# A change to a kernel

A Trainium2 kernel in raw Bass. Each change is traced through the code before it is run; then its result is given, and at the end why.

## The inputs

From the reference program:

~~~python
D_MODEL = 1024
BATCH = 1
SEQ = 256
DEPTH = 2
PLE_DIM = 256
N_EVEN = (DEPTH + 1) // 2
N_ODD = DEPTH // 2
SSD_HEADS = 16
SSD_HEAD_DIM = 64
SSD_INNER = SSD_HEADS * SSD_HEAD_DIM
SSD_GROUPS = 2
SSD_HPG = SSD_HEADS // SSD_GROUPS
SSD_STATE = 128
SSD_CONV = 4
SSD_CHUNK = 128
SSD_XBC = SSD_INNER + 2 * SSD_GROUPS * SSD_STATE
SC_DIM = 1024
SC_CONV = 3
MIX_IN = SSD_INNER + SSD_XBC + SSD_HEADS + 3 * SC_DIM
MIX_OUT = SSD_INNER + SC_DIM
ATTN_HEADS = 16
ATTN_KV_HEADS = 4
ATTN_GROUP = ATTN_HEADS // ATTN_KV_HEADS
ATTN_HEAD_DIM = 64
WINDOW = 128
ATTN_BLOCK = 128
QKV_DIM = (ATTN_HEADS + 2 * ATTN_KV_HEADS) * ATTN_HEAD_DIM
D_FF = ((8 * D_MODEL + 3 * 256 - 1) // (3 * 256)) * 256
ALPHA = (2 * DEPTH) ** 0.25
BETA = (8 * DEPTH) ** -0.25
LN_EPS = 1e-5
RMS_EPS = 1e-5
DEPTH_2 = 1
CHUNK = 64
D_MIX = D_MODEL
HEAD_DIM = 64
D_RWKV = D_MIX // 2
D_SB = D_MIX - D_RWKV
H_RWKV = D_RWKV // HEAD_DIM
H_SB = D_SB // HEAD_DIM
DECAY_LORA = 64
ICLR_LORA = 64
VRES_LORA = 32
def setup_inputs(seed=0):
    out = dict(first_inputs(seed))
    for name, value in second_inputs(seed + 1).items():
        if name != "x":
            out[name + "_2"] = value
    for name, value in third_inputs(seed + 2).items():
        if name != "x":
            out[name + "_3"] = value
    return out
def setup_inputs(seed=0):
    import zlib
    import numpy as np
    out = dict(_drawn_inputs(seed))
    spreads = {}
    factors = {'ssd_conv_b': 6.449,
     'ssd_d': 3.119,
     'ssd_norm_w': 8.0,
     'b_qkv': 5.614,
     'attn_sinks': 8.0,
     'b_o': 3.273,
     'b_ple_gate': 6.59,
     'norm1_g_2': 5.566,
     'norm2_g_2': 18.833,
     'decay_up_2': 4.528,
     'iclr_a0_2': 7.187,
     'k_k_2': 53.048,
     'k_a_2': 3.154,
     'lnx_w_2': 64.0,
     'lnx_b_2': 64.0,
     'q_norm_g_2': 33.081,
     'k_norm_g_2': 45.304,
     'sb_out_g_2': 54.048,
     'router_b_2': 53.896,
     'exp_b1_2': 41.088,
     'exp_b2_2': 64.0,
     'b_ada_3': 4.96,
     'g_pre_3': 3.423,
     'g_post_3': 37.76,
     'g_q_lat_3': 24.439,
     'g_kv_lat_3': 16.622,
     'b_merge_3': 64.0}
    for name, (base, spread) in spreads.items():
        noise = np.random.default_rng([zlib.crc32(name.encode()), seed]).standard_normal(out[name].shape)
        drawn = base * np.exp(spread * noise) if base else spread * noise
        out[name] = jnp.asarray(drawn.astype(out[name].dtype))
    for name, factor in factors.items():
        out[name] = (out[name] * factor).astype(out[name].dtype)
    return out
~~~

## The kernel

This version passes the check below. Parts that the changes do not touch are left out, as marked.

~~~python
import numpy as np
from contextlib import ExitStack
import concourse.bass as bass
from concourse import mybir
F32 = mybir.dt.float32
I32 = mybir.dt.int32
BF16 = mybir.dt.bfloat16
U32 = mybir.dt.uint32
ALU = mybir.AluOpType
ACT = mybir.ActivationFunctionType
AX = mybir.AxisListType.X
P = 128
TOK = 256
NB = TOK // P
D = 1024
DT = D // P
DEPTH = 2
PANEL = 256
# ... lines 19 to 29 left out
HD = 64
# ... lines 31 to 36 left out
RMS_EPS = 1e-6
# ... lines 38 to 55 left out
    at, out = 0, {}
# ... lines 57 to 75 left out
        half = width // 2
# ... lines 77 to 93 left out
    return np.concatenate([np.asarray(m[n], np.float32).reshape(P, w) for n, w in MATRICES], axis=1)
# ... lines 95 to 109 left out
class Signal:
    def __init__(self, sem):
        self.sem, self.base, self.raised = sem, 0, 0
    def at(self, n):
        return self.base + n
# ... lines 115 to 119 left out
    def close(self, n):
        self.base += n
class Core:
    def __init__(self, nc, a, ctx):
# ... lines 124 to 130 left out
        self.ps = ctx.enter_context(nc.psum_tensor("ps", [P, 8, 512], F32))
        self.panel_loaded = [self.counter(f"panel_loaded{s}") for s in range(RING)]
        self.panel_used = self.counter("panel_used")
        self.first_done = self.counter("first_tile_done")
        self.act_evac = self.counter("act_evac")
        self.dve_evac = self.counter("dve_evac")
        self.const_loaded = self.counter("const_loaded")
        self.chain = {e: self.counter(f"{e}_chain") for e in ("pe", "act", "dve", "pool")}
        self.sem_a, self.sem_b, self.sem_c, self.sem_d, self.sem_e = (
            self.counter(n) for n in ("stage_in", "stage_mid", "stage_exp", "stage_mul", "stage_out"))
        self.sem_f, self.sem_g, self.sem_h = self.counter("stage_aux"), self.counter("stage_aux2"), self.counter("stage_end")
        self.shared = [self.counter(f"layer_signal{i}") for i in range(64)]
        self.junk = self.sb("junk", [P, 1])
        self.rstd, self.gain = self.sb("norm_rstd", [P, TOK]), self.sb("norm_gain", [P, DT])
# ... lines 145 to 150 left out
    def sb(self, name, shape, dt=F32):
        return self.ctx.enter_context(self.nc.sbuf_tensor(name, shape, dt))
# ... lines 153 to 155 left out
        at, n = self.v_at[name]
        return self.vec[0:parts, at + i:at + i + 1]
    def vs(self, name):
        at, n = self.v_at[name]
        return self.vec[:, at:at + n]
    def m(self, name, i=0, w=None):
        at, n = self.m_at[name]
        w = w or min(n, P)
        return self.mat[:, at + i * w:at + i * w + w]
# ... lines 165 to 168 left out
    def link(self, which, eng):
        sig = self.chain[which]
        def link(ins):
            sig.base += 1
            ins.then_inc(sig.sem, 1)
            eng.wait_ge(sig.sem, sig.base)
        return link
def next_panel(core, pe):
    i = core.turn
    slot = core.slot_of(i)
# ... lines 179 to 181 left out
def issue_panels(core, sp, upto):
    while core.issued < min(upto, len(core.stream)):
        i = core.issued
        name, j, k0, kn = core.stream[i]
        slot = core.slot_of(i)
# ... lines 187 to 189 left out
        sp.dma_start(core.ring[:, slot, 0:kn * PANEL], w).then_inc(core.panel_loaded[slot].sem, 16)
        core.issued += 1
class NormTail:
    def __init__(self, core, out, src, gain, shift):
        self.core, self.out, self.src, self.gain, self.shift_of = core, out, src, gain, shift
        self.scaled, self.ready = core.sem_g, core.sem_h
    def sums(self, pe):
# ... lines 197 to 199 left out
    def root(self, dve):
        pass
    def scale(self, dve):
# ... lines 203 to 205 left out
    def shift(self, act):
# ... lines 207 to 209 left out
    def wait(self, pe, k):
        pe.wait_ge(self.ready.sem, self.ready.at(k + 1))
    def close(self):
        self.scaled.close(DT)
        self.ready.close(DT)
# ... lines 215 to 223 left out
class Woven:
    def __init__(self, programs):
        self.waiting = [[program, 0] for program in programs]
        self.slot = 0
# ... lines 228 to 232 left out
    def rest(self):
        while any(entry[1] is not None for entry in self.waiting):
            self.advance()
class Weave:
    def __init__(self, pe=(), act=(), dve=(), pool=()):
# ... lines 238 to 244 stand in the diff
    sources, hooks = {p[0]: p[1] for p in parts}, {p[0]: p[2] for p in parts if len(p) > 2}
    mine = []
    i = core.used
    while i < len(core.stream) and (core.stream[i][0] in sources or core.stream[i][0].startswith("ada")):
        mine.append(i)
        i += 1
    assert mine, name
    own = [i for i in mine if core.stream[i][0] in sources]
    kt = {n: max([core.stream[i][2] + core.stream[i][3] for i in own if core.stream[i][0] == n]) for n in sources}
    pairs = list(dict.fromkeys(core.stream[i][0:2] for i in own))
# ... lines 255 to 267 left out
    bank_of, reused, user = {}, {}, {}
# ... lines 269 to 276 left out
    core.wait_tile = wait_tile
    def wait_product(eng, i):
        n = unit_of[last_panel[i // 2]]
        if i % 2 == 0:
            eng.wait_ge(core.first_done.sem, core.first_done.at(n + 1))
        else:
            eng.wait_ge(core.panel_used.sem, core.panel_used.at(last_panel[i // 2] + 1))
    core.wait_product = wait_product
    core.bank_of_tile = lambda i: bank_of[unit_of[last_panel[i // 2]], i % 2]
    def wait_bank(pe, n, c):
        if reused[n, c] is not None:
            n, c = reused[n, c]
            q, i = units[n]
            if fast[q]:
                pe.wait_ge(seven.combined.sem, seven.combined.at(fast_panels.index(i) + 1))
            else:
                wait_tile(pe, 2 * q + c)
    with core.block() as block:
# ... lines 295 to 300 left out
        def _(pe):
# ... lines 302 to 304 left out
            for i in own:
                panel, j, k0, kn = core.stream[i]
                turn, w = next_panel(core, pe)
                assert turn == i, (turn, i)
                last = k0 + kn == kt[panel]
# ... lines 310 to 312 left out
                if fast[q]:
                    half, f = kn // 2, fast_panels.index(i)
                    for product in seven.ORDER:
# ... lines 316 to 319 left out
                        seven.wait(pe, product, f, panel, j, k0)
# ... lines 321 to 343 left out
                for c in range(0 if fast[q] or both else 2):
# ... lines 345 to 347 left out
                    if raw is not None and t < raw.COUNT:
                        for m, k in enumerate(raw.ORDER):
                            raw.before(pe, t, m)
                            mm = pe.matmul(core.ps[:, bank_of[n, c], 0:raw.WIDTH], w[:, k * PANEL + c * P:k * PANEL + c * P + P], raw.moving(k),
                                           start=(m == 0), stop=(m == DT - 1))
                    for k in range(kn if raw is None or t >= raw.COUNT else 0):
                        if raw is not None and t == raw.COUNT:
                            raw.wait(pe, k)
                        if source is not None and i == mine[0] and c == 0:
# ... lines 357 to 364 stand in the diff
                        mm.then_inc(core.first_done.sem, 1)
                    if last:
                        woven.advance()
            woven.rest()
            assert core.turn > mine[-1]
        def evacuations(eng, which):
            link = core.link(which, eng)
            if raw is not None:
                {"act": raw.scalar, "dve": raw.vector}[which](eng)
            woven = weave.on(which, eng)
            for i, (e, take, after) in enumerate(tiles):
                q, c = i // 2, i % 2
                n = unit_of[last_panel[q]]
                if fast[q] and c == 0:
                    for panel in [panel for panel in own if pair_of[panel] == q]:
# ... lines 380 to 390 left out
                        eng.wait_ge(core.panel_used.sem, core.panel_used.at(panel + 1))
# ... lines 392 to 394 left out
                if e == which:
                    if fast[q]:
                        f = fast_panels.index(last_panel[q])
                        eng.wait_ge(seven.combined.sem, seven.combined.at(f + 1))
                        part = seven.tile(f, c)
                    else:
                        wait_product(eng, i)
                        part = core.ps[:, bank_of[n, c], 0:TOK]
                    take(eng, part).then_inc(evac[which].sem, 1)
# ... lines 404 to 438 left out
    core.used = mine[-1] + 1
# ... lines 440 to 446 left out
class SevenProducts:
# ... lines 448 to 453 left out
    def __init__(self, core, s, parts, signals):
        def sb(name, shape):
            return s.enter_context(core.nc.sbuf_tensor("seven_" + name, shape, F32))
        self.core, self.names, self.groups = core, tuple(parts), {}
        self.first_pair, self.moving_of, self.keepers = {}, {}, {}
        for name, (first, moving, keeper, groups) in parts.items():
# ... lines 460 to 463 left out
        self.stage, self.part = sb("stage", [P, 2, 2 * TOK]), sb("part", [P, 3 * P])
        self.second = sb("second", [P, P])
        self.summed, self.turned, self.copied, self.combined = signals
# ... lines 467 to 470 left out
    def wait(self, pe, product, f, name, j, k0):
        if product in self.SUMMED:
            pe.wait_ge(self.summed.sem, self.summed.at(4 * f + self.SUMMED[product]))
        if product in self.TURNED and j == self.first_pair[name]:
            pe.wait_ge(self.turned.sem, self.turned.at(4 * self.groups[name, k0] + self.TURNED[product]))
# ... lines 476 to 479 left out
        at = tile[0] * PANEL + tile[1] * P
# ... lines 481 to 486 left out
    def sums(self, pool, f, i, fast_panels):
        core, summed = self.core, self.summed
        slot, kn = core.slot_of(i), core.stream[i][3]
# ... lines 490 to 517 left out
    def combine_first(self, dve, link, n, one):
        part = self.part
# ... lines 520 to 526 left out
    def keep(self, dve, link, n, panel):
        name, j, k0, _ = panel
        dve.wait_ge(self.combined.sem, self.combined.at(n + 1))
        link(self.keepers[name](dve, j, k0, self.stage[:, n % 2, :].rearrange("p (t n) -> p t n", n=TOK)))
    def close(self, panels):
        self.summed.close(4 * panels)
        self.turned.close(4 * len(self.groups))
        self.copied.close(panels)
        self.combined.close(panels)
# ... lines 536 to 539 left out
        slot = 0
# ... lines 541 to 544 left out
def bcast(ap, shape):
    return ap.to_broadcast(shape)
def copy_tiles(core, dst, eng="act", func=None, bias=None, scale=1.0):
    def take(m):
        if eng == "dve":
            return lambda e, ps: e.tensor_copy(dst(m), ps)
        if bias is None:
            return lambda e, ps: e.activation(dst(m), ps, func or ACT.Copy, scale=scale)
        return lambda e, ps: e.activation(dst(m), ps, func or ACT.Identity, bias=bias(m), scale=scale)
    return take
class Loaded:
    def __init__(self, sig):
        self.sig = sig
    def wait(self, pe, k):
        if k == 0:
            pe.wait_ge(self.sig.sem, self.sig.at(16))
    def sums(self, pe):
# ... lines 562 to 564 left out
    def shift(self, act):
        pass
    def root(self, dve):
        pass
    def scale(self, dve):
        pass
    def close(self):
        pass
class RmsNorm(NormTail):
    def __init__(self, core, out, g, scale, shift):
        gs = core.gain
        super().__init__(core, out, core.x, lambda k: gs[:, k:k + 1], lambda k: shift[:, k:k + 1])
        self.g, self.one_less = g, scale
        self.squared, self.var, self.rooted, self.summed, self.inverse = core.sem_a, core.sem_b, core.sem_c, core.sem_d, core.sem_e
    def sums(self, pe):
        core = self.core
# ... lines 581 to 585 left out
        core = self.core
# ... lines 587 to 592 left out
        core = self.core
# ... lines 594 to 599 left out
    def close(self):
        super().close()
        self.squared.close(DT)
        for sig in (self.var, self.rooted, self.summed, self.inverse):
            sig.close(1)
def ssd_layer(core, run, s):
    nc, ps = core.nc, core.ps
    ident = core.m("ident")
    def sb(name, shape):
        return s.enter_context(nc.sbuf_tensor(name, shape, F32))
# ... lines 610 to 615 left out
    parts, part_of = (s.enter_context(nc.sbuf_tensor(name, [3 * 32, w], BF16)) for name, w in (("acs_parts", TOK), ("acs_select", 32)))
# ... lines 617 to 619 left out
    xd, sq, rstd = xbc, z, seg
# ... lines 621 to 627 left out
    def conv(link, dve, dst, src, w, n, bias=None):
# ... lines 629 to 636 left out
    tiles = []
    for t in range(XBC_T):
        def take(e, p_, t=t):
            if t >= 2:
                e.wait_ge(conv_done.sem, conv_done.at(t - 1))
            return e.activation(xbp[:, t % 2, 4:4 + TOK], p_, ACT.Copy)
# ... lines 643 to 648 left out
        def take(e, p_, t=t):
            e.wait_ge(core.act_evac.sem, core.act_evac.at(C0 + t + 1))
            return e.tensor_tensor(scp[:, t, 4:4 + TOK], scp[:, t, 4:4 + TOK], p_, ALU.mult)
        def after(e, link, wait_tile, t=t):
# ... lines 653 to 656 left out
        def take(e, p_, t=t):
            return e.tensor_tensor(y_sc[:, t, :], y_sc[:, t, :], p_, ALU.mult)
# ... lines 659 to 681 left out
        link = core.link("act", act)
# ... lines 683 to 703 left out
        link(dve.scalar_tensor_tensor(out=dt[:, :], in0=dt[:, :], scalar=0.0, in1=ab[:, :], op0=ALU.max, op1=ALU.add))
        link(dve.tensor_scalar(ab[:, :], dt[:, :], acc[:, 0:1], -1.0, ALU.mult, ALU.mult))
        for c in range(NB):
            link(dve.tensor_tensor_scan(acs[:, c * P:c * P + P], core.m("ones")[0:16, :],
                                        ab[:, c * P:c * P + P], 0.0, ALU.mult, ALU.add))
# ... lines 709 to 740 left out
        for n, src in enumerate([dt[:, 0:P], dt[:, P:2 * P], acs[:, 0:P], acs[:, P:2 * P], dte[:, :]]):
# ... lines 742 to 786 left out
        for part in range(3):
# ... lines 788 to 822 left out
        link = core.link("dve", dve)
# ... lines 824 to 913 left out
    def close():
        for sig, n in ((acs_split, 1), (x_loaded, 16), (dtw_loaded, 16), (vec_loaded, 16), (mat_loaded, 16), (core.sem_e, 1)):
            sig.close(n)
        for sig, n in zip(core.shared, (1, 1, 1, XBC_T, 3, 1, 1, NB, NB, 1, 1, 1, 1, 1, *(SSD_HEADS,) * 5, DT, DT, DT, 1, 1, 1, DT, 1, 1)):
            sig.close(n)
# ... lines 919 to 923 left out
        self.core, self.run, self.n, self.first, self.alpha, self.fill = core, run, n, first, alpha, fill
# ... lines 925 to 927 left out
        self.sem = dict(zip(names, (*core.shared[28:40], *core.shared[61:63])))
# ... lines 929 to 932 left out
    def wait(self, eng, name, i):
        sig = self.sem[name]
        before = self.added_before if name == "x_added_up" else self.n * self.each[name]
        eng.wait_ge(sig.sem, sig.at(before + i))
    def inc(self, name):
        return self.sem[name].sem, 1
# ... lines 939 to 941 left out
        def take(e, p):
            x = self.core.x[:, m, :]
            if m < 6 and self.alpha != 1.0 and not self.split:
                return e.scalar_tensor_tensor(out=x, in0=x, scalar=self.alpha, in1=p, op0=ALU.mult, op1=ALU.add)
            return e.tensor_tensor(x, x, p, ALU.add)
# ... lines 947 to 953 left out
        core, ps, x, sq, ones = self.core, self.core.ps, self.core.x, self.run.sq, self.core.m("ones")
# ... lines 955 to 987 left out
        core, x, sq = self.core, self.core.x, self.run.sq
# ... lines 989 to 1003 left out
        core, x, run = self.core, self.core.x, self.run
# ... lines 1005 to 1011 left out
        core, ps, x, run, rstd = self.core, self.core.ps, self.core.x, self.run, self.core.rstd
        link = core.link("dve", dve)
        def across(t, n):
            return bcast(t[:, :].unsqueeze(1), [P, n, TOK])
        summed = 4 if self.split else 5
# ... lines 1017 to 1031 left out
        link(dve.scalar_tensor_tensor(out=late, in0=late, scalar=self.alpha, in1=across(run.shift, 2), op0=ALU.mult, op1=ALU.add))
# ... lines 1033 to 1043 left out
        link(dve.scalar_tensor_tensor(out=run.shift[:, :], in0=run.offset[:, :], scalar=-1.0, in1=run.offset[:, :], op0=ALU.mult,
                                      op1=ALU.mult))
# ... lines 1046 to 1050 left out
            dve.tensor_tensor(part, part, across(run.offset, 4), ALU.add).then_inc(*self.inc("moved"))
# ... lines 1052 to 1062 left out
    def __init__(self, core, run, first):
        self.core, self.run, self.first = core, run, first
        self.squared, self.var, self.rooted, self.summed, self.inverse = core.sem_a, core.sem_b, core.sem_c, core.sem_d, core.sem_e
    def tensor(self, pe):
        core = self.core
# ... lines 1068 to 1082 left out
        core = self.core
# ... lines 1084 to 1090 left out
    def close(self):
        self.squared.close(DT)
        for sig in (self.var, self.rooted, self.summed, self.inverse):
            sig.close(1)
ADA_BANK = 3
class Modulations:
    def __init__(self, core, run):
        self.core, self.run = core, run
        self.rows_ready, self.folded = core.shared[40:42]
        self.last = {name: max(i for i, p in enumerate(core.stream) if p[0] == name) for name in ("ada2", "ada3")}
    def step(self, pe):
        core = self.core
# ... lines 1103 to 1117 left out
        core, ps, rows = self.core, self.core.ps, self.run.rows
        half = out.shape[-1] // 2
# ... lines 1120 to 1138 left out
    def __init__(self, core, signals, prob, pt, st, mask):
        self.core, self.prob, self.pt, self.st, self.mask = core, prob, pt, st, mask
        names = ("scored", "largest", "shifted", "exped", "summed_up", "inverted", "normed", "turned", "copied", "weighed", "stored")
        self.sem = dict(zip(names, signals))
    def wait(self, eng, name, n):
        eng.wait_ge(self.sem[name].sem, self.sem[name].at(n))
    def inc(self, name):
        return self.sem[name].sem, 1
    def close(self, pairs):
        for name, sig in self.sem.items():
            sig.close(2 * pairs if name in ("scored", "largest") else pairs)
    def scores(self, pe, p):
        ps, S, W = self.core.ps, self.SCORE_AT, self.W
# ... lines 1152 to 1164 left out
        ps, ident = self.core.ps, self.core.m("ident")
# ... lines 1166 to 1174 left out
        ps, pt, T, W = self.core.ps, self.pt, self.TURN_AT, self.W
# ... lines 1176 to 1214 left out
    def store(self, dve, p):
        self.wait(dve, "weighed", p + 1)
        out = self.core.ps[:, self.TURN_AT:self.TURN_AT + 2, self.W:self.W + P]
        self.keep(dve, p, out).then_inc(*self.inc("stored"))
# ... lines 1219 to 1235 left out
    def __init__(self, core, run):
        super().__init__(core, core.shared[42:53], run.prob, run.att_pt, run.st, "band")
        self.run = run
        self.v_turned, self.v_copied = core.shared[53:55]
# ... lines 1240 to 1322 left out
    def __init__(self, core, s, bias):
        self.core, self.bias = core, bias
        self.rest = s.enter_context(core.nc.sbuf_tensor("bias_rest", [BIAS_PARTS * N_EXPERTS, N_BIAS], F32))
        self.loaded, self.cast, self.left = core.shared[58:61]
# ... lines 1327 to 1350 left out
    def close(self):
        for sig, n in ((self.loaded, 16 * BIAS_PARTS), (self.cast, 2), (self.left, 2)):
            sig.close(n)
# ... lines 1354 to 1358 left out
        def sb(name, shape):
            return s.enter_context(core.nc.sbuf_tensor(name, shape, F32))
# ... lines 1361 to 1407 left out
        def take(e, ps, m=m):
            core.wait_tile(e, first + m)
            return e.tensor_tensor(gate[:, m, :], gate[:, m, :], ps, ALU.mult)
# ... lines 1411 to 1435 left out
            def take(e, p):
                e.wait_ge(run.residual_ready.sem, run.residual_ready.at(m + 1))
                return add(e, p)
# ... lines 1439 to 1597 left out
    def wait(eng, name, n):
        eng.wait_ge(sem[name].sem, sem[name].at(n))
    def inc(name):
        return sem[name].up()
# ... lines 1602 to 2105 left out
    def wait(eng, name, n):
        eng.wait_ge(sem[name].sem, sem[name].at(n))
    def inc(name):
        return sem[name].sem, 1
    def diagonal(t):
        return t.rearrange("p (i n) -> p i n", n=P)[:, 0:3:2]
# ... lines 2112 to 2296 left out
    def __init__(self, core, y):
        self.core, self.y = core, y
        self.views = []
# ... lines 2300 to 2327 left out
class UnscaledStart:
    ORDER, BANKS, COUNT, WIDTH = (0, 1, 4, 5, 2, 3, 6, 7), (0, 1, 2, 6), 4, TOK + 1
    SUM_BANK = 7
    def __init__(self, core, s, out, first_tiles):
        def sb(name, shape):
            return s.enter_context(core.nc.sbuf_tensor("unscaled_" + name, shape, F32))
# ... lines 2334 to 2337 left out
    def at(self, eng, name, n):
        eng.wait_ge(self.sem[name].sem, self.sem[name].at(n))
    def inc(self, name):
        return self.sem[name].sem, 1
# ... lines 2342 to 2353 left out
    def wait(self, pe, k):
        self.at(pe, "h_ready", k + 1)
    def gpsimd(self, pool):
        pool.tensor_copy(self.xg[:, :, TOK], self.core.mod3[:, 0:8]).then_inc(*self.inc("columns"))
# ... lines 2358 to 2390 left out
    def take(self, t):
        def take(act, ps):
            self.at(act, "scaled", t + 1)
            return act.activation(self.first_tiles[t], self.first_tiles[t], ACT.Identity, bias=self.added[:, t:t + 1])
        return ("act", take, None)
# ... lines 2396 to 2401 left out
    def __init__(self, sig, eng, u, per_turn):
        self.sig, self.eng, self.u, self.per_turn, self.n = sig, eng, u, per_turn, 0
# ... lines 2404 to 2409 left out
def mixture_of_experts(core, h, halves_of_y, modulation, bias, ring, rw):
# ... lines 2411 to 2414 left out
    X = UNITS - E
    F = E + TOP_K
    ident = core.m("ident")
    with ExitStack() as s:
        def sb(name, shape, dt=F32):
            return s.enter_context(nc.sbuf_tensor("moe_" + name, shape, dt))
# ... lines 2421 to 2550 left out
        def sb2(name, shape, dt=F32):
            return s.enter_context(nc.sbuf_tensor("route_" + name, shape, dt))
# ... lines 2553 to 2588 left out
        with core.block() as block:
# ... lines 2590 to 2709 left out
            def _(dve):
# ... lines 2711 to 2834 left out
                last = last_pair(dve)
# ... lines 2836 to 2846 left out
            def _(sp):
# ... lines 2848 to 2880 left out
                last = last_pair(sp)
# ... lines 2882 to 2887 left out
class ExpertRing:
    def __init__(self, core, s):
        self.core = core
        self.fixed = RING // 2
        self.more = s.enter_context(core.nc.sbuf_tensor("expert_ring", [P, PAIRS - self.fixed + TWICE, 2 * SLOT], F32))
        self.loaded = [core.counter(f"expert_pair{q}") for q in range(PAIRS + TWICE)]
        self.used = core.counter("expert_panel_used")
# ... lines 2895 to 2903 left out
    def panel(self, j, odd=0):
# ... lines 2905 to 2940 left out
class Block3:
    def __init__(self, core, s):
        def sb(name, shape, dt=F32):
            return s.enter_context(core.nc.sbuf_tensor("third_" + name, shape, dt))
# ... lines 2945 to 2948 left out
        self.lat = sb("lat", [P, 4, TOK])
        self.lat_rs = sb("lat_rs", [P, 2 * TOK])
        self.z = sb("z", [P, 8, TOK])
        self.mb = sb("moba_qkv", [P, 12, TOK])
        self.q, self.kv = sb("mla_q", [P, DT, TOK]), sb("mla_kv", [P, DT + 4, TOK])
        self.merge = sb("merge", [P, 2 * DT, TOK])
        self.half_bias, self.gg = sb("half_bias", [P, 2 * DT]), sb("gg", [P, DT])
        self.part = sb("part", [P, 2, TOK])
        self.vt = sb("vt", [P, 2, NB, 4 * P])
        self.prob, self.pt = sb("prob", [P, 2, 2, 3 * P]), sb("pt", [P, 2, 3 * P])
# ... lines 2959 to 2965 stand in the diff
    ps, ident = core.ps, core.m("ident")
    lat, z, mb, q, kv, merge, part, vt = b3.lat, b3.z, b3.mb, b3.q, b3.kv, b3.merge, b3.part, b3.vt
    names = ("squared", "lat_summed", "lat_var", "lat_root", "lat_inverse", "lat_scaled", "angles_done", "sines_done", "swapped", "taken",
             "roped", "keyed", "v_turned", "v_copied", "biases_ready")
    sem = dict(zip(names, core.shared))
    b3.sem = sem
    def wait(eng, name, n):
        eng.wait_ge(sem[name].sem, sem[name].at(n))
    def inc(name):
        return sem[name].sem, 1
    tiles = [lat[:, 3, :]] + [q[:, t, :] for t in range(DT)] + [mb[:, 4 * (i % 2) + i // 2, :] for i in range(MB_ROPES)]
    source = [4] + [b3.Q0 + t + (t // 4) * 2 + 1 for t in range(DT)] + [
# ... lines 2978 to 2985 left out
    def rotations(pe):
        for i, t in enumerate(tiles):
            yield rope_slot[i]
            if i == MLA_ROPES:
                wait(pe, "v_copied", 2)
            if i == MLA_ROPES + 4:
                wait(pe, "v_copied", 4)
            if i >= 2:
                wait(pe, "taken", i if i >= MLA_ROPES else i - 1)
            pe.wait_ge(core.act_evac.sem, core.act_evac.at(source[i]))
            pe.matmul(ps[:, bank(i), 0:TOK], core.m(turned(i)), t, start=True, stop=True).then_inc(*inc("swapped"))
    def tensor(pe):
        yield 4
        wait(pe, "squared", 1)
# ... lines 3000 to 3006 left out
    def values(pe):
        for n in range(4):
            kind, b = divmod(n, NB)
            yield (34, 35, 44, 45)[n]
            if kind == 0:
                pe.wait_ge(core.act_evac.sem, core.act_evac.at(b3.V0 + 4))
                wait(pe, "taken", MLA_ROPES)
            else:
                pe.wait_ge(core.act_evac.sem, core.act_evac.at(b3.MV0 + 4))
                wait(pe, "taken", MLA_ROPES + 4)
            if n >= 1:
                wait(pe, "v_copied", n)
            src = kv[:, DT:, :] if kind == 0 else mb[:, 8:12, :]
# ... lines 3020 to 3022 left out
    def scalar(act):
        yield 3
        act.wait_ge(core.act_evac.sem, core.act_evac.at(3))
        act.activation(b3.lat_sq, lat[:, 0:3, :], ACT.Square).then_inc(*inc("squared"))
# ... lines 3027 to 3038 left out
    def vector(dve):
# ... lines 3040 to 3050 left out
        rs = b3.lat_rs
# ... lines 3052 to 3072 left out
    def gpsimd(pool):
        wait(pool, "roped", 1)
        for t in range(DT):
            pool.wait_ge(core.act_evac.sem, core.act_evac.at(b3.K0[t] + 1))
            pool.tensor_copy(kv[64:96, t, :], lat[64:96, 3, :]).then_inc(*inc("keyed"))
        yield
    def close():
        for name, n in zip(names, (1, 1, 1, 1, 1, 3, 1, 1, MLA_ROPES + MB_ROPES, MLA_ROPES + MB_ROPES, MLA_ROPES + MB_ROPES, DT, 4, 4, 1)):
            sem[name].close(n)
# ... lines 3082 to 3094 left out
def paired_attention(core, b3):
    ps, ident = core.ps, core.m("ident")
# ... lines 3097 to 3105 left out
    def wait(eng, name, n):
        eng.wait_ge(sem[name].sem, sem[name].at(n))
    def inc(name):
        return sem[name].sem, 1
# ... lines 3110 to 3158 left out
    def vector(dve):
        def shift(p):
# ... lines 3161 to 3174 left out
            dve.tensor_scalar(t[:, 1, :], t[:, 0, :], -1.0, None, ALU.mult).then_inc(*inc("shifted"))
        def normalise(p):
            pr, t = prob[:, p % 2], st[:, p % 2]
            wait(dve, "exped", p + 1)
            dve.reciprocal(t[:, 3, :], t[:, 2, :]).then_inc(*inc("inverted"))
# ... lines 3180 to 3184 left out
        def store(p):
            wait(dve, "summed", p + 1)
            o, z = (t[:, p, :].rearrange("p (b n) -> p b n", n=P) for t in (b3.o, b3.z))
            dve.tensor_tensor(o, ps[:, TURN_AT:TURN_AT + 2, W:W + P], z, ALU.mult).then_inc(*inc("stored"))
# ... lines 3189 to 3193 left out
    def scalar(act):
        def exponentials(p):
            pr, t = prob[:, p % 2], st[:, p % 2]
            wait(act, "shifted", p + 1)
            for b, (lo, hi) in enumerate(spans):
                for e in range(2):
                    x = act.activation(pr[:, e, lo:hi], pr[:, e, lo:hi], ACT.Exp, bias=t[:, 1, 2 * b + e:2 * b + e + 1],
                                       accum_out=t[:, 2, 2 * b + e:2 * b + e + 1])
# ... lines 3202 to 3209 left out
        def copy(p):
            wait(act, "turned", p + 1)
            if p >= 1:
                wait(act, "summed", p)
            act.activation(pt[:, :, :], ps[:, TURN_AT:TURN_AT + 2, 0:W], ACT.Copy).then_inc(*inc("copied"))
        steps = sorted([(SCORE[p], 1, p, exponentials) for p in range(PAIRS)] + [(SCORE[p] + 1, 0, p, normalise) for p in range(PAIRS)] + [
            (TURN[p], 2, p, copy) for p in range(PAIRS)], key=lambda x: x[:2])
        yield SCORE[0] - 3
        core.load_table(act, ACT.Exp)
        for slot, _, p, step in steps:
            yield slot
            step(p)
# ... lines 3222 to 3267 stand in the diff
        def silu(ms):
            return [("act", copy_tiles(core, lambda m: z[:, m, :], func=ACT.Silu)(m), None) for m in ms]
        def merge_gate(m):
            return ("act", lambda e, p: e.activation(merge[:, m, :], p, ACT.Tanh, bias=b3.half_bias[:, m:m + 1], scale=0.5), None)
        def mla_out(m):
            return ("dve", lambda e, p: e.scalar_tensor_tensor(out=y[:, m, :], in0=merge[:, m, :], scalar=1.0, in1=p, op0=ALU.add,
                                                               op1=ALU.mult), None)
        def moba_out(m):
            gated = merge[:, DT + m, :]
            def take(e, p):
                return e.scalar_tensor_tensor(out=gated, in0=gated, scalar=1.0, in1=p, op0=ALU.add, op1=ALU.mult)
            def after(e, link, wait_tile):
# ... lines 3280 to 3303 stand in the diff
            pe.wait_ge(b3.stored.sem, b3.stored.at(4))
            yield OB0 - 1
            pe.wait_ge(b3.stored.sem, b3.stored.at(8))
        def positions(act):
            act.dma_start(b3.pos_int[:, :], core.a["positions"]).then_inc(core.const_loaded.sem, 16)
        def merge_biases(act):
            yield 43
            wait(act, "biases_ready", 1)
        def joined(pe, k):
# ... lines 3313 to 3326 stand in the diff
        with ExitStack() as s:
            bias = s.enter_context(nc.sbuf_tensor("bias_parts", [BIAS_PARTS * N_EXPERTS, N_BIAS], BF16))
            first_block(core, bias)
            second_block(core, bias)
        third_block(core)
def tokens_last(x):
    return np.ascontiguousarray(x.reshape(x.shape[0], -1, P).transpose(2, 1, 0))
def column(v):
    return v.reshape(-1, P).T
def panels(w, width=PANEL):
# ... lines 3337 to 3352 left out
def layout(i):
# ... lines 3354 to 3405 left out
    q_lat, kv_lat, k_rope, z_mla, q_mb, k_mb, v_mb, z_mb, merge = np.split(
# ... lines 3407 to 3413 left out
    a["w_ukv"] = panels(np.concatenate([k_nope[:, 0:512], ukv[:, :, 1].reshape(128, 512), k_nope[:, 512:]], axis=1))
    a["w_om"] = panels(f["w_o_mla_3"][0])
    a["w_ob"] = panels(f["w_o_moba_3"][0])
    a["w_out3"] = panels(f["w_out_3"][0])
    a["positions"] = np.ascontiguousarray(np.broadcast_to(f["positions_3"].astype(np.int32).reshape(1, TOK), (P, TOK)))
    return a
def kernel(**inputs):
    import concourse.bacc as bacc
    from concourse.bass_utils import run_bass_kernel_spmd
    nc = bacc.Bacc("TRN2", target_bir_lowering=False, num_devices=1, dynamic_dma_scratch_size=1024)
# ... lines 3424 to 3431 stand in the diff
~~~

## The check

Each version is built for the chip and then run in the instruction-level simulator with its race detector on. The run must end, and the outputs must be finite and agree with the reference within bounds. A version can fail by a data race, a semaphore race, a deadlock, NaN or inf, wrong values, a read of memory that it has not written, or a refusal by the build. The simulator fills memory that was never written with NaN and refuses most reads of bytes that still belong to an earlier tile. The race detector takes semaphore waits and drains, with what follows from them, as order. Queue order serves between TensorE's matmuls and transposes, except in the row-tile case below; on another engine it does not order a compute instruction's write after an earlier compute instruction's read, whatever the distance. It also counts as data races, when nothing orders them, two engines on one PSUM bank and 32-partition quadrant, reads included; two matmuls from different row tiles of one tiling mode into one bank and quadrant; and two Pool instructions in which different Q7 cores both read or both write the same 16 partitions, the cores being counted from each operand's start partition. A wait on an engine's compute instruction covers its earlier compute instructions. Most reads of SBUF or PSUM bytes last written under another tensor's name are refused, padding included.

## Change 1, to the kernel above

~~~diff
--- before.py
+++ after.py
@@ -238,7 +238,7 @@
         self.programs = {"pe": pe, "act": act, "dve": dve, "pool": pool}
     def on(self, which, eng):
         return Woven([program(eng) for program in self.programs[which]])
-def linear(core, name, src, tiles, head=None, act_work=None, pool_work=None, source=None, sync_work=None, weave=None, banks=4, seven=None, raw=None, by_rows=()):
+def linear(core, name, src, tiles, head=None, act_work=None, pool_work=None, source=None, sync_work=None, weave=None, banks=4, seven=None, raw=None, by_rows=(), by_tokens=()):
     nc = core.nc
     weave = weave or Weave()
     parts = [(name, src)] if src is not None else name
@@ -357,8 +357,11 @@
                             source.wait(pe, k)
                         if hook is not None and c == 0:
                             hook(pe, k0 + k)
-                        mm = pe.matmul(core.ps[:, bank_of[n, c], 0:TOK], w[:, k * PANEL + c * P:k * PANEL + c * P + P],
-                                       sources[panel](k0 + k), start=(k0 + k == 0), stop=(k0 + k == kt[panel] - 1))
+                        if panel in by_tokens:
+                            held, moved = sources[panel](k0 + k)[:, c * P:c * P + P], w[:, k * PANEL:k * PANEL + PANEL]
+                        else:
+                            held, moved = w[:, k * PANEL + c * P:k * PANEL + c * P + P], sources[panel](k0 + k)
+                        mm = pe.matmul(core.ps[:, bank_of[n, c], 0:TOK], held, moved, start=(k0 + k == 0), stop=(k0 + k == kt[panel] - 1))
                     if c == 1:
                         mm.then_inc(core.panel_used.sem, 1)
                     elif last:
@@ -2959,7 +2962,10 @@
         self.st = sb("st", [P, 2, 4, 4])
         self.o = sb("o", [P, 8, TOK])
         self.lat_sq = self.merge[:, 0:3, :]
-        self.y, self.out, self.out_sq = self.h, self.mb[:, 0:DT, :], self.q
+        self.y = self.h
+        self.x_rows, self.out_rows = sb("x_rows", [P, NB, D]), sb("out_rows", [P, NB, D])
+        self.gg_row = sb("gg_row", [P, D])
+        self.row_sums, self.row_var = sb("row_sums", [P, NB, 4]), sb("row_var", [P, NB, 2])
 ROPE_BANK, SCORE_AT, TURN_AT = 3, 4, 6
 MLA_ROPES, MB_ROPES = 9, 8
 def projections(core, b3):
@@ -3222,46 +3228,127 @@
     def close():
         for name in names:
             sem[name].close(2 * PAIRS if name == "scored" else PAIRS)
-    b3.stored = sem["stored"]
+    b3.stored, b3.shifted = sem["stored"], sem["shifted"]
     return tensor, scalar, vector, close
-def last_norm(core, b3, first):
-    ps, x = core.ps, core.x
-    out, sq, rs = b3.out, b3.out_sq, core.rstd
-    squared, var, root, summed, inverse, added = core.sem_a, core.sem_b, core.sem_c, core.sem_d, core.sem_e, core.sem_f
-    def tensor(pe):
-        for m in range(DT):
-            yield min(first + m + 1, first + DT - 1)
-            pe.wait_ge(squared.sem, squared.at(m + 1))
-            mm = pe.matmul(ps[:, 4, 0:TOK], core.m("ones"), sq[:, m, :], start=(m == 0), stop=(m == DT - 1))
-        mm.then_inc(summed.sem, 1)
-    def scalar(act):
-        yield first - 1
+class LastNorm:
+    X_SLOTS, GG_SLOT, X_BANKS = (61, 63, 65, 67), 70, (3, 4, 5, 3)
+    def __init__(self, core, b3, first):
+        self.core, self.b3, self.first = core, b3, first
+        names = ("squared", "var", "root", "gg_on_diagonal", "gg_spread", "added", "x_turned", "x_copied")
+        self.sem = dict(zip(names, (core.sem_a, core.sem_b, core.sem_c, core.sem_d, core.sem_e, core.sem_f, core.sem_g, core.sem_h)))
+        self.sem["gg_copied"] = core.shared[39]
+    def wait(self, eng, name, n):
+        eng.wait_ge(self.sem[name].sem, self.sem[name].at(n))
+    def inc(self, name):
+        return self.sem[name].sem, 1
+    def diagonal(self):
+        return self.b3.out_rows[:, 0, :].rearrange("p (k n) -> p k n", n=P)
+    def tensor(self, pe):
+        core, b3 = self.core, self.b3
+        for g, slot in enumerate(self.X_SLOTS):
+            yield slot
+            if g == 0:
+                b3.wait(pe, "taken", MLA_ROPES + MB_ROPES)
+                b3.wait(pe, "v_copied", 4)
+                pe.wait_ge(b3.shifted.sem, b3.shifted.at(8))
+            if g == 3:
+                self.wait(pe, "x_copied", 1)
+            for i in range(4):
+                c, k = divmod(4 * g + i, DT)
+                mm = pe.transpose(core.ps[:, self.X_BANKS[g], i * P:i * P + P], core.x[:, k, c * P:c * P + P], core.m("ident"))
+            mm.then_inc(*self.inc("x_turned"))
+        yield self.GG_SLOT
+        self.wait(pe, "gg_on_diagonal", 1)
+        self.wait(pe, "x_copied", 3)
+        for k in range(DT):
+            mm = pe.matmul(core.ps[:, 4 + k // 4, k % 4 * P:k % 4 * P + P], core.m("ones"), self.diagonal()[:, k, :], start=True, stop=True)
+        mm.then_inc(*self.inc("gg_spread"))
+    def gpsimd(self, pool):
+        yield 30
+        b3 = self.b3
+        b3.wait(pool, "biases_ready", 1)
+        b3.wait(pool, "keyed", DT)
+        pool.tensor_tensor(self.diagonal(), bcast(self.core.m("ident").unsqueeze(1), [P, DT, P]),
+                           bcast(b3.gg[:, :].unsqueeze(2), [P, DT, P]), ALU.mult).then_inc(*self.inc("gg_on_diagonal"))
+    def scalar(self, act):
+        core, b3 = self.core, self.b3
+        flat = b3.x_rows[:, :, :].rearrange("p c n -> p (c n)")
+        for g, slot in enumerate(self.X_SLOTS):
+            yield slot
+            self.wait(act, "x_turned", g + 1)
+            act.activation(flat[:, 512 * g:512 * g + 512], core.ps[:, self.X_BANKS[g], :], ACT.Copy).then_inc(*self.inc("x_copied"))
+        yield self.GG_SLOT
+        self.wait(act, "gg_spread", 1)
+        for i in range(2):
+            act.activation(b3.gg_row[:, 512 * i:512 * i + 512], core.ps[:, 4 + i, :], ACT.Copy).then_inc(*self.inc("gg_copied"))
         core.load_table(act, ACT.Sqrt)
-        yield first + DT - 1
-        act.wait_ge(var.sem, var.at(1))
-        act.activation(rs[:, :], rs[:, :], ACT.Sqrt).then_inc(root.sem, 1)
-        for half in range(2):
-            act.wait_ge(added.sem, added.at(half + 1))
-            act.dma_start(core.a["out"][:, 4 * half:4 * half + 4, :], x[:, 4 * half:4 * half + 4, :]).then_inc(core.const_loaded.sem, 16)
-        act.wait_ge(core.const_loaded.sem, core.const_loaded.at(48))
-    def vector(dve):
-        yield first + DT - 1
-        dve.wait_ge(summed.sem, summed.at(1))
-        dve.tensor_scalar(rs[:, :], ps[:, 4, 0:TOK], 1.0 / D, RMS_EPS, ALU.mult, ALU.add).then_inc(var.sem, 1)
-        dve.wait_ge(root.sem, root.at(1))
-        dve.reciprocal(rs[:, :], rs[:, :]).then_inc(inverse.sem, 1)
-        dve.wait_ge(inverse.sem, inverse.at(1))
-        link = core.link("dve", dve)
-        for half in range(2):
-            part = slice(4 * half, 4 * half + 4)
-            link(dve.tensor_tensor(out[:, part, :], out[:, part, :], bcast(rs[:, :].unsqueeze(1), [P, 4, TOK]), ALU.mult))
-            dve.tensor_tensor(x[:, part, :], x[:, part, :], out[:, part, :], ALU.add).then_inc(added.sem, 1)
-    return tensor, scalar, vector
+        for t in range(DT):
+            yield self.first + t
+            q, c = divmod(t, NB)
+            core.wait_product(act, self.first + t)
+            act.activation(b3.q[:, t, :], core.ps[:, core.bank_of_tile(self.first + t), 0:PANEL], ACT.Square, scale=0.5,
+                           accum_out=b3.row_sums[:, c, q:q + 1]).then_inc(*self.inc("squared"))
+            if q == 3:
+                self.wait(act, "var", c + 1)
+                act.activation(b3.row_var[:, c, 1:2], b3.row_var[:, c, 1:2], ACT.Sqrt).then_inc(*self.inc("root"))
+    def take(self, t):
+        b3 = self.b3
+        q, c = divmod(t, NB)
+        part = slice(q * PANEL, q * PANEL + PANEL)
+        def take(dve, ps):
+            if t == 0:
+                self.wait(dve, "gg_copied", 2)
+            self.wait(dve, "squared", t + 1)
+            if q == 3:
+                self.variance(dve, c)
+            return dve.tensor_tensor(b3.out_rows[:, c, part], ps, b3.gg_row[:, part], ALU.mult)
+        return ("dve", take, None)
+    def variance(self, dve, c):
+        sums, var = self.b3.row_sums, self.b3.row_var
+        dve.scalar_tensor_tensor(out=var[:, c, 1:2], in0=sums[:, c, 3:4], scalar=1.0 / D, in1=var[:, c, 0:1], op0=ALU.mult,
+                                 op1=ALU.add).then_inc(*self.inc("var"))
+    def vector(self, dve):
+        b3 = self.b3
+        link = self.core.link("dve", dve)
+        sums, var, x, out = b3.row_sums, b3.row_var, b3.x_rows, b3.out_rows
+        def before_last(c):
+            self.wait(dve, "squared", 5 + c)
+            link(dve.tensor_reduce(var[:, c, 0:1], sums[:, c, 0:3], AX, ALU.add))
+            link(dve.tensor_scalar(var[:, c, 0:1], var[:, c, 0:1], 1.0 / D, RMS_EPS, ALU.mult, ALU.add))
+        def inverse(c):
+            self.wait(dve, "root", c + 1)
+            link(dve.reciprocal(var[:, c, 1:2], var[:, c, 1:2]))
+        def add(c, half):
+            part = slice(512 * half, 512 * half + 512)
+            dve.scalar_tensor_tensor(out=x[:, c, part], in0=out[:, c, part], scalar=var[:, c, 1:2], in1=x[:, c, part], op0=ALU.mult,
+                                     op1=ALU.add).then_inc(*self.inc("added"))
+        for c in range(NB):
+            yield self.first + 4 + c
+            before_last(c)
+        yield self.first + 6
+        self.wait(dve, "x_copied", 4)
+        for c in range(NB):
+            if c == 1:
+                yield self.first + 7
+            inverse(c)
+            add(c, 0)
+            add(c, 1)
+    def store(self, sp):
+        core, x = self.core, self.b3.x_rows
+        for n in range(2 * NB):
+            c, half = divmod(n, 2)
+            self.wait(sp, "added", n + 1)
+            sp.dma_start(core.a["out"][:, c, 512 * half:512 * half + 512], x[:, c, 512 * half:512 * half + 512]).then_inc(core.const_loaded.sem, 16)
+        sp.wait_ge(core.const_loaded.sem, core.const_loaded.at(80))
+    def close(self):
+        for name, n in (("squared", DT), ("var", 2), ("root", 2), ("gg_on_diagonal", 1), ("gg_spread", 1), ("added", 4), ("x_turned", 4),
+                        ("x_copied", 4), ("gg_copied", 2)):
+            self.sem[name].close(n)
 def third_block(core):
     nc, x = core.nc, core.x
     with ExitStack() as s:
         b3 = Block3(core, s)
-        lat, z, mb, q, kv, merge, o, y, out, h = b3.lat, b3.z, b3.mb, b3.q, b3.kv, b3.merge, b3.o, b3.y, b3.out, b3.h
+        lat, z, mb, q, kv, merge, o, y, h = b3.lat, b3.z, b3.mb, b3.q, b3.kv, b3.merge, b3.o, b3.y, b3.h
         start = UnscaledStart(core, s, h, [lat[:, m, :] for m in range(4)])
         def plain(dst, ms):
             return [("act", copy_tiles(core, lambda m: dst[:, m, :])(m), None) for m in ms]
@@ -3280,24 +3367,19 @@
                 wait_tile(e, OB0 + m)
                 e.tensor_tensor(y[:, m, :], y[:, m, :], gated, ALU.add).then_inc(y_ready.sem, 1)
             return ("dve", take, after)
-        def scaled_out(m):
-            def take(e, p):
-                e.activation(b3.out_sq[:, m, :], p, ACT.Square, scale=0.5).then_inc(core.sem_a.sem, 1)
-                return e.activation(out[:, m, :], p, ACT.Copy, scale=b3.gg[:, m:m + 1])
-            return ("act", take, None)
         tiles = ([start.take(t) for t in range(start.COUNT)] + plain(mb, range(4)) + silu(range(4)) + plain(q, range(4)) + silu((4, 5)) + plain(q, range(4, 8))
                  + silu((6, 7)) + plain(kv, range(4)) + plain(mb, (4, 5)) + plain(kv, range(8, 12)) + plain(mb, (6, 7))
                  + plain(kv, range(4, 8)) + plain(mb, range(8, 12)) + [merge_gate(m) for m in range(16)])
         OM0 = len(tiles)
         OB0, OUT0 = OM0 + DT, OM0 + 2 * DT
-        tiles += [mla_out(m) for m in range(DT)] + [moba_out(m) for m in range(DT)] + [scaled_out(m) for m in range(DT)]
+        last = LastNorm(core, b3, OUT0)
+        tiles += [mla_out(m) for m in range(DT)] + [moba_out(m) for m in range(DT)] + [last.take(t) for t in range(DT)]
         b3.Q0, b3.MQ0, b3.MK0, b3.V0, b3.MV0, b3.K0 = 12, 4, 28, 30, 40, (24, 25, 26, 27, 36, 37, 38, 39)
         pe_work, act_work, dve_work, pool_work, close = projections(core, b3)
         def wait(eng, name, n):
             eng.wait_ge(b3.sem[name].sem, b3.sem[name].at(n))
         b3.wait = wait
         pe_att, act_att, dve_att, close_att = paired_attention(core, b3)
-        pe_last, act_last, dve_last = last_norm(core, b3, OUT0)
         y_ready = core.shared[25]
         def outputs(pe):
             yield OM0 - 1
@@ -3313,14 +3395,14 @@
             pe.wait_ge(y_ready.sem, y_ready.at(k + 1))
         sources = [("w_in3", lambda k: h[:, k, :]), ("w_uq", lambda k: lat[:, k, :]), ("w_ukv", lambda k: lat[:, 2, :]),
                    ("w_om", lambda k: o[:, k, :]), ("w_ob", lambda k: o[:, 4 + k, :]), ("w_out3", lambda k: y[:, k, :], joined)]
-        linear(core, sources, None, tiles, act_work=positions, banks=3, raw=start,
-               weave=Weave((*pe_work, pe_att, outputs, pe_last), (start.shift, act_work, act_att, merge_biases, act_last),
-                           (dve_work, dve_att, dve_last), (pool_work,)))
+        linear(core, sources, None, tiles, act_work=positions, sync_work=last.store, banks=3, raw=start, by_tokens=("w_out3",),
+               weave=Weave((*pe_work, pe_att, outputs, last.tensor), (start.shift, act_work, act_att, merge_biases, last.scalar),
+                           (dve_work, dve_att, last.vector), (pool_work, last.gpsimd)))
+        last.close()
         close()
         close_att()
-        for sig, n in ((core.sem_a, DT), (core.sem_b, 1), (core.sem_c, 1), (core.sem_d, 1), (core.sem_e, 1), (core.sem_f, 2), (y_ready, DT)):
-            sig.close(n)
-        core.const_loaded.close(48)
+        y_ready.close(DT)
+        core.const_loaded.close(80)
 def blocks_kernel(nc, a):
     with ExitStack() as ctx:
         core = Core(nc, a, ctx)
@@ -3424,8 +3506,8 @@
     arrays = layout(inputs)
     a = {n: nc.dram_tensor(f"{n}_dram", v.shape, mybir.dt.from_np(v.dtype), kind="ExternalInput").ap()
          for n, v in arrays.items()}
-    a["out"] = nc.dram_tensor("out_dram", (P, DT, TOK), F32, kind="ExternalOutput").ap()
+    a["out"] = nc.dram_tensor("out_dram", (P, NB, D), F32, kind="ExternalOutput").ap()
     blocks_kernel(nc, a)
     r = run_bass_kernel_spmd(nc, [{f"{n}_dram": v for n, v in arrays.items()}], core_ids=[0])
     out = r.results[0]["out_dram"]
-    return np.ascontiguousarray(out.transpose(2, 1, 0)).reshape(1, TOK, D)
+    return np.ascontiguousarray(out.transpose(1, 0, 2)).reshape(1, TOK, D)
~~~

### Trace

1. Hunks in order.
- `linear` gains `by_tokens`; for `w_out3` the stationary operand is `y[:, k, c*P:c*P+P]`, the moving one the 256-column weight slice, so tile (q, c) is tokens × features.
- `Block3`: new SBUF `x_rows`, `out_rows` [P,2,1024], `gg_row` [P,1024], `row_sums` [P,2,4], `row_var` [P,2,2].
- `b3.shifted` exported; `last_norm` replaced by `LastNorm`: PE transposes of x into banks 3,4,5,3, gg spread into banks 4,5, ACT copies and squares, DVE variance, scale and add, SP store. Semaphores `sem_a`..`sem_h`, `shared[39]`.
- `third_block`: `scaled_out` removed, `last.take` tiles on DVE, new weave entries, `sync_work=last.store`, `const_loaded` closed at 80.
- Output becomes [P, NB, D], host transpose (1,0,2).

2. Indices. The tile list counts 4+4+4+4+2+4+2+4+2+4+2+4+4+16 = 60, consistent with `Q0 = 12` and `MV0 = 40`. So OM0 = 60, OB0 = 68, OUT0 = `first` = 76, and the last tiles are 76..83. With t = 0..7, `divmod(t, NB)` gives q = 0..3, c = 0,1, matching `q, c = i // 2, i % 2`. Output [128 tokens, 256 features] fits `0:TOK` since PANEL = TOK = 256. Host element [p, c, d] becomes token c*128+p. Shapes agree.

3. Space. Added per partition: 8192 + 8192 + 4096 + 32 + 16 bytes, about 20 KiB. The total cannot be formed, since the ring size and lines 2945 to 2948 are left out.

4. Transposes of x. g=0 writes bank 3 (`ROPE_BANK`) after `taken` 17, `v_copied` 4 and `shifted` 8; banks 4,5 (`SCORE_AT`) follow for g=1,2 on the same PE queue. g=3 reuses bank 3: could it overwrite the g=0 result? `self.wait(pe, "x_copied", 1)` precedes it. 4g+i = 0..15 gives c = 0 for g=0,1 and c = 1 for g=2,3, landing at `flat[512*g...]` = c*1024 + k*128. ACT reads each bank after `x_turned` g+1. Layout and order hold; the score readers in lines 3161 to 3174 are left out.

5. gg spread. Pool writes `diagonal()` (inside `out_rows[:, 0, :]`) after `biases_ready`; GpSimd touches SBUF only. PE waits `gg_on_diagonal` 1 and `x_copied` 3, which frees banks 4 (g=1) and 5 (g=2). Each matmul has `start=True` on its own 128 columns; the Trainium skill, "PSUM — Partial Sum Buffer", states that this flag clears the bits of the bank and leaves the data, so the four blocks survive. DVE first overwrites `out_rows[:, 0, 0:256]` at t=0 after `gg_copied` 2, which follows `gg_spread` and so the PE reads. That reuse is ordered.

6. PSUM tiles 76..83 have two readers now. ACT squares after `core.wait_product`; DVE `take` waits `squared` t+1 before its read, so the two engines never share a bank at once. PE reuse of the bank goes through `wait_tile` on the DVE evacuation, which follows the ACT read. `b3.q[:, t, :]` is written as junk after product 76+t, later on PE than all attention reads of q. No conflict here.

7. Counts. `squared` 8, `var` 2, `root` 2, `added` 4, `x_turned` 4, `x_copied` 4, `gg_copied` 2, all as in `close`. `const_loaded`: 16 for positions + 4×16 = 80; the old 48 was 16 + 2×16. The positions DMA is consumed long before any `added`, and 80 is the total of all these increments, so the wait for 80 has one meaning. Where `sync_work` is called lies in left-out lines.

8. Arithmetic. Old: rs = 1/sqrt(sum((0.5p)²)/D + eps), x += p·gg·rs. New: three partial sums reduced, times 1/D plus eps, fourth added by `variance` as sums[3]/D + var0. The values match.

9. DVE order. Slot handling (lines 228 to 232, 404 onward) is left out; `tensor(pe)` advancing after each `last` tile and the old `yield first + DT - 1` running after the final tile fit a step at slot i running after tile i. On that reading: after tile 80 (t=4, q=2, c=0) `before_last(0)` waits `squared` 5, the q=2, c=0 square, correct; after 81 `before_last(1)` waits 6. Both are linked, so `variance` reads var0 in order. Tile 82: `take` waits `squared` 7, runs `variance(0)`, ACT waits `var` 1, roots, DVE `inverse(0)` waits `root` 1. No cycle: ACT step t=6 needs only PE and `var` 1; `squared` 8 comes after root(0).

10. Neighbours on DVE at slot 82. Sequence: `variance` (inc `var`), then `dve.tensor_tensor(b3.out_rows[:, c, part], ps, b3.gg_row[:, part], ALU.mult)` writing `out_rows[:, 0, 768:1024]` with `.then_inc(evac[which].sem, 1)`, then `wait x_copied 4`, `inverse(0)`, `add(0, 0)`, `add(0, 1)`. `add(0, 1)` reads `out[:, 0, 512:1024]`, which includes those bytes. Is that write ordered before the read? No wait on `dve_evac` is printed, `after` is None, and `root` 1 descends only from `variance`, which is earlier than the write. The Trainium skill, "VectorE: DVE Perf Modes", warns that a same-engine read-after-write without a semaphore can read stale data. But `inverse` is `link(dve.reciprocal(...))`: DVE waits on an instruction issued after the write, and the check states that a wait on an engine's compute instruction covers its earlier compute instructions. The link closes it, and covers tiles 76, 78, 80 too.

11. Last trip, c=1. Slot 83: tile 83 `take` (variance(1), write of `out_rows[:, 1, 768:1024]`), then `inverse(1)` with its link, then the adds; the same cover applies. If slot i ran before tile i, `inverse(0)` would wait `root` 1 ahead of `variance(0)` and hang; `before_last` waiting 5+c and the old final yield argue for the after-tile reading, though the line is unseen.

12. Small tensors. `variance(c)` writes `var[:, c, 1:2]`, first write. ACT sqrt in place after `var` c+1; the reciprocal after `root` c+1. `variance(1)` touches `var[:, 1, :]`, disjoint from the scalar `var[:, 0, 1:2]` that `add(0, ·)` reads. ACT writes `row_sums[:, c, 3]` while DVE reduces `[:, c, 0:3]`: different elements. `x_rows` is written by ACT under its own name, read after `x_copied` 4, stored after `added` n+1 in matching (c, half) order. Every byte is written before its read.

13. Removed waits. `pe_last` and the old ACT store waits went with the old `last_norm`; in `LastNorm`, `core.x` is only read by PE. Bank 3 is `ADA_BANK` in earlier blocks only as far as printed; with `banks=3` the linear tiles' bank set is in left-out lines 269 to 276, and bank 3 already served the rotations in this block.

14. Weighing. No printed line yields a certain fault. Open points rest on unseen code: SBUF total after 20 KiB of growth, the score-bank readers behind `shifted` 8, slot timing, and prior use of `sem_a`..`sem_h` by `UnscaledStart`. The riskiest new access is `add(c, 1)` reading `out_rows[:, c, 768:1024]` just written on DVE, closed by `link(dve.reciprocal(var[:, c, 1:2], var[:, c, 1:2]))`. The version is expected to pass, with a race or a space refusal as the remaining risks.

Verdict before the run: it passes the check (chance of passing: 66 in 100).

### Result

The version passed the check. It also gave the right result on a Trainium2 chip.

## Why change 1 passed

A near version failed with a data race:

~~~text
PsumBankConflict: PSUM bank conflict (core 0): Activation READ(ps) and the earlier DVE READ(ps) both use PSUM bank 0, partitions 0-31, and nothing orders them: the earlier instruction is DVE instruction #1961 and engine Activation is only synchronized with DVE instructions through #1956.
Prior Instruction I-13694 : DVE TensorTensor wait:S[panel_used]>=218 out=[dt.float32@third_out_rows_set+1536:[[2048, 128], [1, 256]]] in=[dt.float32@ps_set:[[4096, 128], [1, 256]], dt.float32@third_gg_row_set+512:[[1024, 128], [1, 256]]] op=AluOpType.mult  update:S[dve_evac]++1
[cut]
~~~

From that version to this one:

~~~diff
--- before.py
+++ after.py
@@ -3299,8 +3299,13 @@
             if t == 0:
                 self.wait(dve, "gg_copied", 2)
-            if t < 5:
-                self.wait(dve, "squared", t + 1)
+            self.wait(dve, "squared", t + 1)
+            if q == 3:
+                self.variance(dve, c)
             return dve.tensor_tensor(b3.out_rows[:, c, part], ps, b3.gg_row[:, part], ALU.mult)
         return ("dve", take, None)
+    def variance(self, dve, c):
+        sums, var = self.b3.row_sums, self.b3.row_var
+        dve.scalar_tensor_tensor(out=var[:, c, 1:2], in0=sums[:, c, 3:4], scalar=1.0 / D, in1=var[:, c, 0:1], op0=ALU.mult,
+                                 op1=ALU.add).then_inc(*self.inc("var"))
     def vector(self, dve):
         b3 = self.b3
@@ -3311,8 +3316,4 @@
             link(dve.tensor_reduce(var[:, c, 0:1], sums[:, c, 0:3], AX, ALU.add))
             link(dve.tensor_scalar(var[:, c, 0:1], var[:, c, 0:1], 1.0 / D, RMS_EPS, ALU.mult, ALU.add))
-        def variance(c):
-            self.wait(dve, "squared", 7 + c)
-            dve.scalar_tensor_tensor(out=var[:, c, 1:2], in0=sums[:, c, 3:4], scalar=1.0 / D, in1=var[:, c, 0:1], op0=ALU.mult,
-                                     op1=ALU.add).then_inc(*self.inc("var"))
         def inverse(c):
             self.wait(dve, "root", c + 1)
@@ -3327,13 +3328,10 @@
         yield self.first + 6
         self.wait(dve, "x_copied", 4)
-        variance(0)
-        inverse(0)
-        add(0, 0)
-        yield self.first + 7
-        variance(1)
-        add(0, 1)
-        inverse(1)
-        add(1, 0)
-        add(1, 1)
+        for c in range(NB):
+            if c == 1:
+                yield self.first + 7
+            inverse(c)
+            add(c, 0)
+            add(c, 1)
     def store(self, sp):
         core, x = self.core, self.b3.x_rows
~~~

The place most open to failure is the PSUM bank of each `w_out3` tile, which now has two readers: the ScalarE `ACT.Square` in `LastNorm.scalar` and the VectorE `tensor_tensor` in `take`. Both become ready on the same product wait, so only `self.wait(dve, "squared", t + 1)` separates them. In this version that wait covers all eight tiles, and the Square raises `squared` itself.

The deciding rule comes from the check and the message: two engines on one bank and quadrant need an order, reads included. The Trainium skill, "PSUM — Partial Sum Buffer", agrees: a ScalarE read against a VectorE read raises `PSUM_COLLISION` and can return wrong data.

The near version guarded the wait with `if t < 5:`. Its message names I-13694, which writes `third_out_rows_set+1536` and reads `third_gg_row_set+512`. Since 1536 = 1024 + 512, that is c = 1, q = 2, so t = 5, the first tile left without the wait. The Activation instruction is cut from the message; it is likely the Square of that same tile in bank 0. The near version on a chip: not run.

The same diff moves `variance` behind this wait. Its read of `sums[:, c, 3:4]` still follows `squared` 7 and 8, as it did in the near version through the removed `self.wait(dve, "squared", 7 + c)`, so this move mends no second fault.

The trace in hindsight. Step 6 decided it: "DVE `take` waits `squared` t+1 before its read". Step 14 ranked `add(c, 1)` as riskiest; the failure on record lies in the shared PSUM read instead.

Resting on left-out lines: step 3 (SBUF total), step 4 (score readers behind `shifted` 8), step 6 (attention reads of `q`, `wait_tile`), step 7 (`sync_work`, the positions wait), steps 9 and 11 (slot timing, inferred) and step 13 (bank set, closed by analogy with the rotations).

The result settles the space doubt, the slot order, and, for the race detector, the score banks and the reuse of `sem_a`..`sem_h`. The chip run confirms the values.

To carry over. When a change gives one PSUM tile both a ScalarE and a VectorE reader, check that a semaphore orders the two reads on every trip of the loop, the last ones included. A shared wait on the matmul does not order them against each other.
